# A change to a kernel

A Trainium2 kernel in raw Bass. Each change is traced through the code before it is run; then its result is given, and at the end why.

## The inputs

From the reference program:

~~~python
D_MODEL = 1024
BATCH = 1
SEQ = 512
DEPTH = 1
GRID_W = 64
CTX_LEN = 256
MIX_W = D_MODEL
GDN_W = MIX_W // 2
GDN_DK = 128
GDN_DV = 128
GDN_HEADS = GDN_W // GDN_DV
SSM_W = MIX_W - GDN_W
SSM_HEADDIM = 64
SSM_HEADS = SSM_W // SSM_HEADDIM
SSM_GROUPS = 2
SSM_STATE = 128
SHORT_CONV = 3
CHUNK = 64
D_FF = ((8 * D_MODEL // 3 + 127) // 128) * 128
FFN_CONV = 3
EPS = 1e-6
GDN_SPLITS = (GDN_HEADS * GDN_DK, GDN_HEADS * GDN_DK, GDN_HEADS * GDN_DV, GDN_W, 2 * GDN_HEADS, 2 * GDN_HEADS)
SSM_SPLITS = (SSM_W, SSM_W, SSM_GROUPS * SSM_STATE, SSM_GROUPS * SSM_STATE, 2 * SSM_HEADS)
IN_DIM = sum(GDN_SPLITS) + sum(SSM_SPLITS)
GDN_CONV_CH = 2 * GDN_HEADS * GDN_DK + GDN_HEADS * GDN_DV
SSM_CONV_CH = SSM_W + 2 * SSM_GROUPS * SSM_STATE
DEPTH_2 = 2
Q_BLOCK = 128
N_A = DEPTH_2 // 2
N_B = DEPTH_2 - N_A
ALPHA = (2.0 * DEPTH_2) ** 0.25
BETA = (8.0 * DEPTH_2) ** -0.25
A_HEAD_DIM = 64
A_HEADS = D_MODEL // A_HEAD_DIM
LORA_W = 64
LORA_A = 64
LORA_G = 128
def setup_inputs(seed=0):
    out = dict(first_inputs(seed))
    for name, value in second_inputs(seed + 1).items():
        if name != "x":
            out[name + "_2"] = value
    return out
def setup_inputs(seed=0):
    import zlib
    import numpy as np
    out = dict(_drawn_inputs(seed))
    spreads = {}
    factors = {'ctx': 3.745,
     'c_ctx': 5.155,
     'b_ada': 3.844,
     'norm1_g': 2.746,
     'gdn_norm_g': 6.624,
     'ssm_conv_b': 7.277,
     'ssm_D': 35.432,
     'ssm_norm_g': 4.793,
     'norm2_g': 3.63,
     'ffn_conv_b': 8.0,
     'a_w1_2': 8.0,
     'a_w2_2': 8.0,
     'a_a0_2': 7.003,
     'a_k_k_2': 19.452,
     'a_k_a_2': 5.488,
     'a_lnx_g_2': 5.904,
     'a_lnx_b_2': 8.0,
     'b_subln_g_2': 5.179}
    for name, (base, spread) in spreads.items():
        noise = np.random.default_rng([zlib.crc32(name.encode()), seed]).standard_normal(out[name].shape)
        drawn = base * np.exp(spread * noise) if base else spread * noise
        out[name] = jnp.asarray(drawn.astype(out[name].dtype))
    for name, factor in factors.items():
        out[name] = (out[name] * factor).astype(out[name].dtype)
    return out
~~~

## The kernel

This version passes the check below. Parts that the changes do not touch are left out, as marked.

~~~python
from collections import namedtuple
from contextlib import ExitStack
import numpy as np
import concourse.bass as bass
from concourse import mybir
F32 = mybir.dt.float32
ALU = mybir.AluOpType
ACT = mybir.ActivationFunctionType
AX = mybir.AxisListType
def named(**items):
    return namedtuple("Named", list(items))(**items)
class Program:
# ... lines 13 to 15 left out
P = 128
D = 1024
KD = D // P
SEQ = 512
CTX = 256
TOK = SEQ + CTX
# ... lines 22 to 25 left out
KF = DFF // P
# ... lines 27 to 35 left out
NEG = -1e30
RING = 3
# ... lines 38 to 66 left out
def bucket_onehot():
# ... lines 68 to 71 left out
    b = np.where(rel > 0, 16, 0) + np.where(n < 8, n, np.minimum(large, 15))
# ... lines 73 to 85 stand in the diff
    order += [(w, i) for w in ("w_r", "w_k") for i in range(2)] + [("lora", 0)] + [("w_v", i) for i in range(2)]
    order += [("w_o", i) for i in range(2)]
    order += [("mlp_up0", i) for i in range(8)] + [("mlp_down0", i) for i in range(8)]
    order += [("w_kv", i) for i in range(4)] + [("w_q", i) for i in range(2)]
    order += [("w_o2", i) for i in range(2)]
    order += [("mlp_up1", i) for i in range(8)] + [("mlp_down1", i) for i in range(8)]
    return order
def build(nc, t, out):
    g = Program(nc, t, out)
    with ExitStack() as ctx:
        def sb(name, n):
            return ctx.enter_context(nc.sbuf_tensor(name, [P, n], F32))
        def sem(name):
            return ctx.enter_context(nc.semaphore(name))
        ring = sb("weight_ring", RING * SLOT)
        g.slots = [ring[:, i * SLOT:(i + 1) * SLOT] for i in range(RING)]
# ... lines 102 to 107 left out
        g.psum = ctx.enter_context(nc.psum_tensor("psum", [P, 4096], F32))
        g.banks = [g.psum[:, 512 * i:512 * (i + 1)] for i in range(8)]
# ... lines 110 to 112 left out
        g.landed = [sem(f"weights_landed{i}") for i in range(RING)]
        g.acc_ready = sem("acc_ready")
        g.acc_free = sem("acc_free")
        g.ada_ready = sem("ada_ready")
        g.mod_staged = sem("mod_staged")
        g.mod_turned = sem("mod_turned")
# ... lines 119 to 125 stand in the diff
                g.release.append((g.ada_ready, adas))
            else:
                groups += {"lora": 3, "down_a": 1, "down_b": 1, "mlp_down0": 1, "mlp_down1": 1}.get(name, 4)
                g.release.append((g.acc_ready, groups))
        g.loaded = 0
        g.used = 0
        for stage in STAGES:
            stage(g)
def view(g, at, *shape):
    n = int(np.prod(shape))
    v = g.arena[:, at:at + n]
    assert at + n <= 35712, (at, n)
    if len(shape) == 2:
        v = v.rearrange("p (a b) -> p a b", b=shape[1])
    if len(shape) == 3:
        v = v.rearrange("p (a b c) -> p a b c", b=shape[1], c=shape[2])
    return v
# ... lines 143 to 150 left out
def stream_weights(g, sp, chunks, ahead=RING):
    end = min(g.used + chunks + ahead, len(g.order))
    for n in range(g.loaded, end):
        if n >= RING:
            sp.wait_ge(*g.release[n - RING])
        name, i = g.order[n]
        src = g.t[name][i]
        sp.dma_start(g.slots[n % RING][:, 0:src.shape[1]], src).then_inc(g.landed[n % RING], 16)
    g.loaded = end
def chunk_at(g, pe, n, kt, cols):
    pe.wait_ge(g.landed[n % RING], 16 * (n // RING + 1))
    return g.slots[n % RING][:, 0:kt * cols].rearrange("p (k m) -> p k m", k=kt)
# ... lines 163 to 167 left out
        for off, rhs, width in parts:
# ... lines 169 to 184 left out
def stage_norm1(g):
    nc = g.nc
    with ExitStack() as ctx:
# ... lines 188 to 194 left out
        cs = view(g, CS_AT, KD, 32)
# ... lines 196 to 199 left out
        with nc.Block() as block:
            @block.sync
            def _(sp):
                sp.dma_start(cv[:, :, :], g.t["cc"]).then_inc(s.cond_in, 16)
                sp.dma_start(xc[:, 0:4, :], g.t["xc"][:, 0:4, :]).then_inc(s.x_in, 16)
                sp.dma_start(g.consts[:, 0:FIRST_CONSTS], g.t["consts"][:, 0:FIRST_CONSTS]).then_inc(s.consts_in, 16)
# ... lines 206 to 214 stand in the diff
            def _(pe):
# ... lines 216 to 231 left out
            def _(act):
                act.wait_ge(s.cond_in, 16)
                act.wait_ge(s.padded, 1)
                act.activation(cs[:, :, 0:2], cv[:, :, :], ACT.Silu).then_inc(s.c_silu, 1)
# ... lines 236 to 247 left out
            def _(dve):
                dve.memset(cs[:, :, :], 0.0).then_inc(s.padded, 1)
# ... lines 250 to 272 left out
                dve.wait_ge(s.gain, 2)
# ... lines 274 to 279 stand in the diff
def first_gain(g, dve, gain, ks, done):
    part = gain[:, ks, :]
# ... lines 282 to 285 left out
CS_AT = SMALL_AT - 32 * KD
GAIN_AT = 33024
def mod_chunk(g, pe, n, i, cs):
    w = chunk_at(g, pe, n, KD, 512)
    bank = g.banks[7]
    cols = slice((i % 4) * P, (i % 4 + 1) * P)
    for k in range(KD):
        for j in range(4):
            mm = pe.matmul(bank[32 * j:32 * j + 32, cols], cs[:, k, :], w[:, k, j * P:(j + 1) * P],
                           start=(k == 0), stop=(k == KD - 1), skip_group_check=True)
    mm.then_inc(g.ada_ready, 1)
def mod_bank(g, part):
    return g.banks[7 if part == 2 else 6]
def mod_turn(g, pe, staged, part, blocks=range(4)):
# ... lines 300 to 302 left out
def mod_rows(g, part, blocks=slice(0, 4)):
# ... lines 304 to 306 left out
    bias = bcast(g.v.b_ada[:, 16 * part:16 * part + 16].rearrange("p (i j) -> p i j", j=4)[:, blocks], 3, [P, n, 4, 2])
# ... lines 308 to 310 left out
class Chain:
    def __init__(self, eng, sem):
        self.eng, self.sem, self.n = eng, sem, 0
    def __call__(self, ins):
        ins.then_inc(self.sem, 1)
        self.n += 1
        self.eng.wait_ge(self.sem, self.n)
# ... lines 318 to 321 left out
RAW_AT = 35712 - 192
# ... lines 323 to 328 stand in the diff
    for name, n, both, at in (("k", 4, 1, 4), ("v", 4, 1, 8), ("q", 4, 0, 0)):
        tiles += [(name, i, both, g.v.gdn_cw, 12, at + i, None) for i in range(n)]
    for name, n, both, at in (("xs", 4, 1, 0), ("B", 2, 1, 4), ("C", 2, 0, 6)):
        tiles += [(name, i, both, g.v.ssm_cw, 8, at + i, at + i) for i in range(n)]
# ... lines 333 to 338 left out
    cs = view(g, CS_AT, KD, 32)
# ... lines 340 to 348 left out
    jobs = [(*tok[i], c) for i, cs_ in ((0, range(6)), (1, range(4)), (2, range(6)), (3, range(3)), (1, (4, 5)), (3, (3, 4, 5)))
# ... lines 350 to 371 left out
    with ExitStack() as ctx:
        s = stage_sems(g, ctx, "consts_late", "mod_sum", "gain", "weighed", "h_done", "small_rows", "rows_out", "small_ready", "small_out", "centre", "tap", "conv_done",
                       "silu_done", "mod_done", "sq", "sums", "var", "root", "inv", "spread", "unit", "turned", "copied",
# ... lines 375 to 389 stand in the diff
                for j in range(4, 12):
                    c, done = late_ada(j), 10 * (j - 4)
                    w = g.slots[c % RING][:, :].rearrange("p (k n) -> p k n", k=KD)
                    pool.wait_ge(g.landed[c % RING], 16 * (c // RING + 1))
# ... lines 394 to 400 left out
            def _(pe):
                def first_products(w):
                    for k_ in range(KD):
                        pe.wait_ge(s.h_done, 2 * (k_ + 1))
                        for i in range(3):
                            for off, lo, width in ((0, CTX, SEQ), (1, 0, CTX)):
                                mm = pe.matmul(g.banks[2 * ((group0 + i) % 3) + off][:, 0:width], w[:, k_, i * P:(i + 1) * P],
                                               h[:, k_, lo:lo + width], start=(k_ == 0), stop=(k_ == KD - 1))
# ... lines 409 to 417 stand in the diff
                    if j == 8:
                        pe.wait_ge(g.mod_staged, 3)
                    pe.wait_ge(s.weighed, 10 * (j - 3))
                    w = g.slots[late_ada(j) % RING][:, 0:1024].rearrange("p (k n) -> p k n", k=2)
                    cols = slice((j % 4) * P, (j % 4 + 1) * P)
                    for k_ in (0, 1):
                        for q_ in range(4):
# ... lines 425 to 431 stand in the diff
                    for off, lo, width in ((0, CTX, SEQ), (1, 0, CTX))[:1 + tiles[i][2]]:
                        for k_ in range(KD):
                            mm = pe.matmul(g.banks[2 * (group % 3) + off][:, 0:width], w[:, k_, (i % 4) * P:(i % 4 + 1) * P],
                                           h[:, k_, lo:lo + width], start=(k_ == 0), stop=(k_ == KD - 1))
                    mm.then_inc(g.acc_ready, 1)
# ... lines 437 to 501 left out
                def gate_totals():
                    pe.wait_ge(s.unit, 8)
                    pe.wait_ge(s.cum_exp, 5)
                    for r, h_ in enumerate(halves):
                        pe.matmul(g.banks[5 + r][:, 0:48].rearrange("p (c n) -> p c n", c=NC), g.c.ones[h_, :],
                                  g_decay[h_, :, :], start=True, stop=True).then_inc(s.cum, 1)
                def turns(first, end):
# ... lines 509 to 525 stand in the diff
                            norm_sums(1)
                        if (i, m) == (5, 0):
# ... lines 528 to 545 left out
                        if (i, m) == (6, 2):
                            turns(19, 23)
# ... lines 548 to 555 stand in the diff
                        pe.wait_ge(s.small_out, 1)
# ... lines 557 to 565 left out
            def _(act):
                for k_ in range(KD):
                    if k_ == 4:
                        act.wait_ge(s.gain, 2)
                    for side, lo, hi in ((1, 0, CTX), (0, CTX, TOK)):
                        act.activation(h[:, k_, lo:hi], h[:, k_, lo:hi], ACT.Identity,
                                       bias=g.mod[:, k_, side:side + 1],
                                       scale=gain[:, k_, side:side + 1]).then_inc(s.h_done, 1)
                def silu_of(i):
                    name, m, both = tiles[i][0:3]
                    act.wait_ge(s.conv_done, i + 1)
                    width = TOK if both else SEQ
                    act.activation(dst[name][:, m, :], acc[:, i % 3, 0:width], ACT.Silu).then_inc(s.silu_done, 1)
                def small_rows():
                    act.wait_ge(s.small_rows, 1)
                    act.activation(raw_rows[:, 0, :], g.banks[6][:, 0:P], ACT.Copy).then_inc(s.rows_out, 1)
                    act.activation(raw_rows[0:64, 1, :], g.banks[7][0:64, 0:P], ACT.Copy).then_inc(s.rows_out, 1)
                def small_tokens():
                    act.wait_ge(s.small_ready, 1)
                    act.activation(raw[:, :, :], g.banks[6][:, 256:448].rearrange("p (c n) -> p c n", c=NC),
                                   ACT.Copy).then_inc(s.small_out, 1)
                def softplus():
# ... lines 588 to 590 left out
                    act.activation(sp_[:, :, 0:24], az[:, :, 0:24], ACT.Exp, scale=-1.0).then_inc(s.small_a, 1)
                    act.activation(neg_a, g.v.a_log, ACT.Exp).then_inc(s.small_a, 1)
                    act.wait_ge(s.small_a, 3)
                    act.activation(sp_[:, :, 0:24], sp_[:, :, 0:24], ACT.Ln, bias=1.0).then_inc(s.small_a, 1)
# ... lines 595 to 604 left out
                def copy_turned(first, end):
                    for j in range(first, end):
# ... lines 607 to 612 left out
                        act.activation(to[:, c, :], g.banks[1 + 2 * (j % 2)][:, 0:n * P], ACT.Copy).then_inc(s.copied, 1)
# ... lines 614 to 623 left out
                for i, (name, m, both, cw, step, at, cb) in enumerate(tiles[:n_conv]):
# ... lines 625 to 627 left out
                    for off, lo, width in sides(both):
                        bias = g.v.ssm_cb[:, cb:cb + 1] if cb is not None else 0.0
                        act.activation(acc[:, i % 3, lo:lo + width], g.banks[2 * ((group0 + i) % 3) + off][:, 0:width],
                                       ACT.Identity, bias=bias,
                                       scale=cw[:, step + at:step + at + 1]).then_inc(s.centre, 1)
# ... lines 633 to 667 left out
            def _(dve):
# ... lines 669 to 695 left out
                def take_sums(b):
                    first, end, at = batches[b]
                    scale = float(P) if b == 2 else 1.0
# ... lines 699 to 710 left out
                def take_turned(j):
                    to, src, n, c = jobs[j]
                    dve.wait_ge(s.turned, j + 1)
                    if j == 10:
                        dve.wait_ge(s.spread, 8)
                        dve.wait_ge(s.small_v, 8)
                        dve.wait_ge(s.gates, 3)
                    dve.tensor_copy(to[:, c, :], g.banks[1 + 2 * (j % 2)][:, 0:n * P]).then_inc(s.taken, 1)
# ... lines 719 to 762 left out
                inverse_norms()
# ... lines 764 to 772 stand in the diff
                dve.tensor_tensor(g_tail[:, :, :], g_tail[:, :, :], g_beta[:, :, :], ALU.mult).then_inc(s.tails, 1)
                dve.wait_ge(s.tails, 2)
# ... lines 775 to 781 stand in the diff
def turned_halves(ap, lvl, which):
# ... lines 783 to 815 left out
def stage_mixers(g):
# ... lines 817 to 828 left out
    ltm = [view(g, 7168 + 512 * i, 8, 64) for i in range(2)]
    t, xs = view(g, 8192, 8, 64), view(g, 8704, 8, 64)
    tt = [view(g, 9216 + 512 * i, 8, 64) for i in range(2)]
    tte, X, kde = view(g, 10240, 8, 64), view(g, 10752, 4, P), view(g, 11264, 2, 4, P)
    r0, r2 = g.slots[0], g.slots[2]
    wt = r0[:, 0:1024].rearrange("p (q b n) -> p q b n", q=2, b=8)
    S = [r0[:, 1024 + 1024 * i:2048 + 1024 * i].rearrange("p (b n) -> p b n", b=8) for i in (0, 1)]
    qd = r0[:, 3072:4096].rearrange("p (d h n) -> p d h n", d=2, h=4)
    gms = r2[:, 0:1024].rearrange("p (h n) -> p h n", h=8)
    hs = [r2[:, 512 * d:512 * d + 512] for d in (0, 1)]
    mts = [r0[:, 3072:4096].rearrange("p (h n) -> p h n", h=8), r2[:, 1024:2048].rearrange("p (h n) -> p h n", h=8)]
    tmp = r2[:, 1024:1536]
    dtx = [r2[:, 2048 + 512 * d:2560 + 512 * d].rearrange("p (h n) -> p h n", h=8) for d in (0, 1)]
# ... lines 842 to 857 left out
    def masked(i, lvl):
# ... lines 859 to 867 left out
    with ExitStack() as ctx:
# ... lines 869 to 871 left out
        with nc.Block() as block:
# ... lines 873 to 876 left out
            def _(pool):
# ... lines 878 to 905 left out
                def tt_init(i):
                    pool.wait_ge(s.ltm, masked(i, 0))
# ... lines 908 to 1184 left out
            def _(act):
# ... lines 1186 to 1190 left out
                def keys_scaled(i):
                    if i >= 1:
                        act.wait_ge(s.p, 8 * i)
                    for d in (0, 1):
                        for head in range(4):
                            b = 4 * d + head
                            act.activation(kde[:, d, head, :], k_tok[:, VISIT[d][i], head * P:(head + 1) * P], ACT.Copy,
                                           scale=g_tail[:, i, b:b + 1]).then_inc(s.kde, 1)
# ... lines 1199 to 1402 left out
def rms_act(g, act, s, inv, dst, gain, bias):
    act.wait_ge(s.var, 1)
    act.activation(inv, inv, ACT.Sqrt).then_inc(s.root, 1)
    for k in range(KD):
        act.wait_ge(s.scaled, k + 1)
        act.activation(dst[:, k, :], dst[:, k, :], ACT.Identity, bias=bias(k) if bias else 0.0,
                       scale=gain(k)).then_inc(s.normed, 1)
# ... lines 1410 to 1425 left out
    chunk0, group0 = g.used, g.groups
# ... lines 1427 to 1577 left out
    half = SEQ // 2
# ... lines 1579 to 1583 left out
    p1, u2, v = (view(g, FFN_P1_AT + 512 * i, 2, half) for i in range(3))
# ... lines 1585 to 1589 left out
    ALL = UP + 8
    chunk0, group0 = g.used, g.groups
# ... lines 1592 to 1629 left out
                def product(c, i, left, right):
                    up, r = c < UP, c if c < UP else UP + (c - UP) // 2
                    first, last = up or (c - UP) % 2 == 0, up or (c - UP) % 2 == 1
                    if first and r >= 1:
                        if i == 0:
                            pe.wait_ge(s.p1, r)
                        elif i == 6:
                            pe.wait_ge(g.acc_free, free_groups(r))
                        elif i == 5 and r > UP:
                            pe.wait_ge(s.added, 3 * (r - UP))
                        else:
                            pe.wait_ge(s.took, 6 * (r - 1) + (0, 1, 3, 5, 2, 6)[i])
                    for pair in ((0, 1) if up else (0,)):
                        for j in range(depth(c)):
                            if c == 0 and pair == 0 and i < 2:
                                pe.wait_ge(s.normed, 4 * i + j + 1)
                            mm = pe.matmul(g.banks[i][:, pair * half:(pair + 1) * half], left[:, j, pair * P:(pair + 1) * P],
                                           right(j), start=first and j == 0, stop=last and j == depth(c) - 1)
                    if i < 6:
                        mm.then_inc(s.prod, 1)
                    else:
                        mm.then_inc(g.acc_ready, 4 if up else 1)
# ... lines 1652 to 1922 left out
    chunk0, group0 = g.used, g.groups
    near, far = slice(0, HALF), slice(HALF, SEQ)
    side = [view(g, V_AT + 1024 * n, 4, HALF) for n in range(4)]
    s1 = view(g, 20480, 4, 256)
    p1, u2, v_ = (view(g, 21504 + 512 * n, 2, HALF) for n in range(3))
# ... lines 1928 to 1971 left out
                def product(c, i, left, right):
                    if c == 1:
                        if i != 1:
                            pe.wait_ge(g.acc_free, group0 + 4)
                    elif i == 0:
                        pe.wait_ge(s.p1, c - 1)
                    elif i == 6:
                        pe.wait_ge(g.acc_free, group0 + 4 * c)
                    else:
                        pe.wait_ge(s.took, 6 * (c - 2) + (0, 1, 3, 5, 2, 6)[i])
                    for pair in (0, 1):
                        cols = slice(pair * P, (pair + 1) * P)
                        for j in range(4):
                            mm = pe.matmul(g.banks[i][:, pair * HALF:(pair + 1) * HALF], left[:, j, cols], right[:, j, :],
                                           start=j == 0, stop=j == 3)
                    if i < 6:
                        mm.then_inc(s.prod, 1)
                    else:
                        mm.then_inc(g.acc_ready, 4)
# ... lines 1991 to 2200 left out
    prod, e_inv, e_t, ysq = sig, ls, lr, ls
# ... lines 2202 to 2217 left out
        both = psum[:, :].rearrange("p (b n) -> p b n", b=8)[:, first:first + step + 1:step, :]
# ... lines 2219 to 2849 left out
NORM_STAT_AT, SQUARE_AT, SHIFT_AT, FIRST_AT, TOTAL_AT = 12288, 12800, 13824, 14336, 14464
# ... lines 2851 to 2861 left out
def residual_product(g, src, begun=(), three=(0, 2, 4)):
# ... lines 2863 to 2865 left out
    total, power = view(g, TOTAL_AT, SEQ), view(g, TOTAL_AT + SEQ, SEQ)
    chunk0, group0 = g.used, g.groups
    quarters = range(4)
    banks = [g.banks[three[m % 3]] for m in range(KD)]
# ... lines 2870 to 2958 left out
HEAD_SEMS = ("var", "root", "inv", "mean_all", "inv_all", "centred", "scaled", "normed")
# ... lines 2960 to 2966 left out
def head_act(g, act, s, n):
# ... lines 2968 to 2970 left out
    for k in range(KD):
        act.wait_ge(s.scaled, k + 1)
        act.activation(x[:, k, :], x[:, k, :], ACT.Identity, bias=g.v.ln_b[:, 8 * n + k:8 * n + k + 1],
                       scale=g.v.ln_g[:, 8 * n + k:8 * n + k + 1]).then_inc(s.normed, 1)
# ... lines 2975 to 2996 left out
HALF = SEQ // 2
def mlp(g, norm):
# ... lines 2999 to 3003 left out
    p1, u2, v = (view(g, at, 2, HALF) for at in (MLP_P1_AT, MLP_U2_AT, MLP_V_AT))
    chunk0, group0 = g.used, g.groups
    UP, ALL = 8, 16
# ... lines 3007 to 3011 left out
    total, power = ([at[:, HALF * h:HALF * h + HALF] for h in (0, 1)] for at in (g.c.lvl, g.c.scan))
# ... lines 3013 to 3023 left out
    with ExitStack() as ctx:
# ... lines 3025 to 3036 left out
        with nc.Block() as block:
# ... lines 3038 to 3041 left out
            def _(pe):
                def product(c, i, left, right):
                    up, r = c < UP, c if c < UP else UP + (c - UP) // 2
                    first, last = up or c % 2 == 0, up or c % 2 == 1
                    if first and r >= 1:
                        if i == 0:
                            pe.wait_ge(s.p1, r)
                        elif i == 6:
                            pe.wait_ge(g.acc_free, free_groups(r))
                        elif i == 5 and r > UP:
                            pe.wait_ge(s.added, 3 * (r - UP))
                        else:
                            pe.wait_ge(s.took, 6 * (r - 1) + (0, 1, 3, 5, 2, 6)[i])
                    for pair in ((0, 1) if up else (0,)):
                        k = 4 if up else 8
                        for j in range(k):
                            if c == 0 and pair == 0 and i < 2:
                                pe.wait_ge(s.normed, 4 * i + j + 1)
                            mm = pe.matmul(g.banks[i][:, pair * HALF:(pair + 1) * HALF], left[:, j, pair * P:(pair + 1) * P],
                                           right(j), start=first and j == 0, stop=last and j == k - 1)
                    if i < 6:
                        mm.then_inc(s.prod, 1)
                    else:
                        mm.then_inc(g.acc_ready, 4 if up else 1)
# ... lines 3066 to 3095 left out
                for c in range(ALL):
                    a11, a12, a21, a22, s1 = quads(c)
                    landed(pe, c)
                    if c < UP:
                        b11, b21, b22 = (lambda j: x[:, j, lo]), (lambda j: x[:, 4 + j, lo]), (lambda j: x[:, 4 + j, hi])
                        r1, r2, r3, r4 = (lambda j, t=t: t[:, j, :] for t in up_t)
                    else:
# ... lines 3103 to 3106 left out
                        r1, r2, r4 = (lambda j: t1[:, j0 + j, :]), (lambda j: t2[:, j0 + j, :]), (lambda j: t4_of(j0 + j))
# ... lines 3108 to 3197 left out
            def _(dve):
# ... lines 3199 to 3202 left out
                def up_first(c):
                    dve.wait_ge(s.p1, c + 1)
                    dve.wait_ge(s.prod, 6 * c + (2 if c else 3))
                    dve.tensor_tensor(rows_of(c, 0)[:, :, lo], half_bank(1), p1, ALU.add).then_inc(s.took, 1)
                def up_others(c):
                    dve.wait_ge(s.prod, 6 * c + 5)
                    dve.tensor_tensor(u2, half_bank(4), p1, ALU.add).then_inc(s.took, 1)
# ... lines 3210 to 3238 left out
                def down_first(m):
# ... lines 3240 to 3243 left out
                    dve.wait_ge(s.p1, r + 1)
                    dve.tensor_tensor(x[:, m, lo], x[:, m, lo], p1[:, 0, :], ALU.add).then_inc(s.added, 1)
                def down_others(m):
# ... lines 3247 to 3249 left out
                    dve.tensor_tensor(u2_, g.banks[4][:, lo], p1[:, 0, :], ALU.add).then_inc(s.took, 1)
# ... lines 3251 to 3272 left out
                def add_up(m):
                    for n in range(4 * m, 4 * m + 4):
                        h = parts[n][1]
                        if m > 0 or n >= 2:
                            if m == 0:
                                dve.wait_ge(s.shifted, 4)
                            else:
                                part_ready(dve, n)
                                dve.wait_ge(s.total, n - 3)
                            dve.tensor_tensor(total[h], total[h] if m else part(n - 2), part(n), ALU.add).then_inc(s.total, 1)
# ... lines 3283 to 3333 left out
Q_AT, PROB_AT, REV_AT, O_AT = 0, 12288, 16384, 28160
LAM_AT = 32256
NH = 8
NEAR = 2 * P
SCALE = 64 ** -0.5
QKV_SIDE_AT = (20480, 21504, 22528, 13312)
QKV_S1_AT, QKV_P1_AT = 14336, 29696
def stage_qkv(g):
# ... lines 3342 to 3344 left out
    rev = view(g, REV_AT, NH, NEAR)
# ... lines 3346 to 3351 left out
    p1, u2, v_ = (view(g, QKV_P1_AT + 512 * n, 2, HALF) for n in range(3))
    chunk0, group0 = g.used, g.groups
    ALL = 6
# ... lines 3355 to 3357 left out
    def landed(eng, c):
        eng.wait_ge(g.landed[(chunk0 + c) % RING], 16 * ((chunk0 + c) // RING + 1))
    def values(c):
        return c in (2, 3)
    def out_part(c, half, toks):
        if values(c):
            return v[:, 2 * toks:2 * toks + 2, 512 * half + 256 * (c - 2):512 * half + 256 * (c - 2) + 256]
        rows_ = (k if c < 2 else q)[:, 4 * half + 2 * (c % 2):4 * half + 2 * (c % 2) + 2, :]
# ... lines 3366 to 3372 stand in the diff
                sp.dma_start(onehot[0:32, :], g.t["onehot"]).then_inc(s.tables, 16)
                sp.dma_start(table[0:32, :], g.t["rel_bias"]).then_inc(s.tables, 16)
                sp.wait_ge(s.line_sb, 2)
                sp.dma_start(rel, line[0:NH, :]).then_inc(s.line_out, 16)
                sp.wait_ge(s.line_out, 16)
                sp.dma_start(rev[:, :, :], windows).then_inc(s.rev, 16)
                stream_weights(g, sp, ALL)
                sp.wait_ge(s.rev, 16)
            @block.tensor
            def _(pe):
                def product(c, i, left, right):
                    if c >= 1:
                        if i == 0:
                            pe.wait_ge(s.p1, c)
                        elif i == 6:
                            pe.wait_ge(g.acc_free, group0 + 4 * c)
                        else:
                            pe.wait_ge(s.took, 6 * (c - 1) + (0, 1, 3, 5, 2, 6)[i])
                    elif i == 6:
                        pe.wait_ge(s.line_sb, 2)
                    for pair in (0, 1):
                        cols = slice(pair * P, (pair + 1) * P)
                        for j in range(4):
                            if c == 0 and pair == 0 and i < 2:
                                pe.wait_ge(s.normed, 4 * i + j + 1)
                            bank = g.banks[i][:, pair * HALF:(pair + 1) * HALF]
                            if values(c):
                                mm = pe.matmul(bank, right[:, j, cols], left[:, j, :], start=j == 0, stop=j == 3)
                            else:
                                mm = pe.matmul(bank, left[:, j, cols], right[:, j, :], start=j == 0, stop=j == 3)
                    if i < 6:
                        mm.then_inc(s.prod, 1)
                    else:
                        mm.then_inc(g.acc_ready, 4)
                def bias_line():
                    pe.wait_ge(s.tables, 32)
# ... lines 3409 to 3414 stand in the diff
                    a11, a12, a21, a22, s1 = quads(c)
                    landed(pe, c)
# ... lines 3417 to 3426 stand in the diff
                    pe.wait_ge(s.w_sums, 4 * c + 2)
# ... lines 3428 to 3437 stand in the diff
                    pe.wait_ge(s.w_sums, 4 * c + 4)
                    product(c, 6, a12, b22)
# ... lines 3440 to 3468 left out
            def _(act):
                head_act(g, act, s, 1)
                act.wait_ge(s.line, 1)
                act.activation(line[0:NH, 0:512], g.banks[6][0:NH, :], ACT.Copy).then_inc(s.line_sb, 1)
                act.activation(line[0:NH, 512:640], g.banks[7][0:NH, 0:128], ACT.Copy).then_inc(s.line_sb, 1)
                for c in range(ALL):
                    act.wait_ge(s.prod, 6 * c + 1)
# ... lines 3476 to 3482 stand in the diff
            @block.vector
            def _(dve):
                chain = Chain(dve, s.chain)
# ... lines 3486 to 3492 stand in the diff
                        dve.wait_ge(s.took, 6 * c)
                        dve.wait_ge(g.acc_free, group0 + 4 * c)
                    dve.wait_ge(s.p1, c + 1)
                    dve.wait_ge(s.prod, 6 * c + (2 if c else 3))
                    add(c, out_part(c, 0, 0), 1, p1).then_inc(s.took, 1)
                    dve.wait_ge(s.prod, 6 * c + 5)
                    add(c, u2, 4, p1).then_inc(s.took, 1)
# ... lines 3500 to 3524 left out
                dve.tensor_reduce(lam[:, 0:2], lprod[:, :, :], AX.X, ALU.add).then_inc(s.lam, 1)
                for c in range(1, ALL):
# ... lines 3527 to 3530 left out
                        chain(dve.tensor_scalar(lam[:, 3:4], lam[:, 2:3], -LAMBDA_INIT, None, ALU.add))
# ... lines 3532 to 3538 stand in the diff
    g.groups += 4 * ALL
HEADS_OUT = [(k_, m) for m in range(3) for k_ in range(4)]
HEADS_BANKS = (0, 2, 3)
def stage_attention(g):
    nc = g.nc
    q, k, v = view(g, Q_AT, KD, SEQ), view(g, K_AT, KD, SEQ), view(g, V_AT, 4, D)
    rev, o, out = view(g, REV_AT, NH, NEAR), view(g, O_AT, NH, 4, P), view(g, Q_AT, KD, SEQ)
# ... lines 3546 to 3548 left out
    lam, gain = view(g, LAM_AT + 3, 1), view(g, LAM_AT + 4, 1)
    units = [(h, i) for h in range(NH) for i in range(4)]
# ... lines 3551 to 3556 stand in the diff
            turns["unit", it - 3] = len(turns)
        if early <= it < early + 4:
            turns["head", it - early] = len(turns)
    for h in range(4, NH):
        turns["head", h] = len(turns)
    with ExitStack() as ctx:
        s = stage_sems(g, ctx, "gain", "chain", "scores", "top", "max", "exp", "attn", "turned", "copied", "values", "sq",
                       "oev", "var", "root", "rinv", "scaled")
        with nc.Block() as block:
            @block.sync
            def _(sp):
                stream_weights(g, sp, 0)
            @block.tensor
            def _(pe):
                def scores(u):
# ... lines 3572 to 3586 stand in the diff
                    pe.wait_ge(s.attn, u + 1)
# ... lines 3588 to 3610 left out
                def early_out(times):
                    w = chunk_at(g, pe, g.used, KD, 512)
                    for k_, m in ahead[:times]:
                        pe.wait_ge(s.exp, 2 * n - (0 if m else 2))
# ... lines 3615 to 3630 left out
                for h in range(4, NH):
                    turn_head(h)
            @block.scalar
            def _(act):
# ... lines 3635 to 3646 stand in the diff
                    act.wait_ge(s.turned, t + 1)
                    if u >= 2:
                        act.wait_ge(s.values, u - 1)
                    act.activation(turned[u % 2][:, 0:i + 1, :],
                                   g.banks[4 + t % 2][:, 0:(i + 1) * P].rearrange("p (j n) -> p j n", n=P),
                                   ACT.Copy).then_inc(s.copied, 1)
                def square(u):
# ... lines 3654 to 3657 left out
                    act.activation(junk, o[:, h, i, :], ACT.Square,
                                   accum_out=power[:, u:u + 1]).then_inc(s.sq, 1)
                def root(half):
                    act.wait_ge(s.var, half + 1)
                    part = var[:, 16 * half:16 * half + 16]
                    act.activation(part, part, ACT.Sqrt).then_inc(s.root, 1)
                def head_out(h):
                    t = turns["head", h]
                    act.wait_ge(s.turned, t + 1)
                    act.activation(out[:, h, :], g.banks[4 + t % 2][:, :], ACT.Copy, scale=gain).then_inc(s.copied, 1)
# ... lines 3668 to 3684 left out
            def _(dve):
                chain = Chain(dve, s.chain)
                dve.tensor_scalar(gain, g.v.subln, 1.0 - LAMBDA_INIT, None, ALU.mult).then_inc(s.gain, 1)
# ... lines 3688 to 3697 stand in the diff
                    dve.wait_ge(s.exp, 2 * (u + 1))
# ... lines 3699 to 3701 left out
                    p0, p1 = prob[u % 4][:, 0, 0:width], prob[u % 4][:, 1, 0:width]
                    dve.scalar_tensor_tensor(p0, p1, coef[:, u:u + 1], p0, ALU.mult, ALU.add).then_inc(s.attn, 1)
# ... lines 3704 to 3707 left out
                def variance(half):
                    part = slice(16 * half, 16 * half + 16)
                    dve.wait_ge(s.sq, 16 * (half + 1))
# ... lines 3711 to 3713 left out
                def inverse(half):
                    part = slice(16 * half, 16 * half + 16)
                    dve.wait_ge(s.root, half + 1)
                    dve.reciprocal(var[:, part], var[:, part]).then_inc(s.rinv, 1)
                def scale(h):
# ... lines 3719 to 3741 left out
def stage_last_norm(g):
    x = view(g, X_AT, KD, SEQ)
    with ExitStack() as ctx:
        s = stage_sems(g, ctx, *HEAD_SEMS)
# ... lines 3746 to 3784 left out
def layout(i):
    w_in = i["w_in"][0]
# ... lines 3787 to 3808 left out
    return dict(
# ... lines 3810 to 3813 left out
        ada=tiled(i["w_ada"][0], 512), w_in=tiled(np.concatenate([k, v, q, xs, bc, zg, zs], 1), 512),
# ... lines 3815 to 3834 left out
~~~

## The check

Each version is built for the chip and then run in the instruction-level simulator with its race detector on. The run must end, and the outputs must be finite and agree with the reference within bounds. A version can fail by a data race, a semaphore race, a deadlock, NaN or inf, wrong values, a read of memory that it has not written, or a refusal by the build. The simulator fills memory that was never written with NaN and refuses most reads of bytes that still belong to an earlier tile.

## Change 1, to the kernel above

~~~diff
--- before.py
+++ after.py
@@ -73,13 +73,11 @@
     assert (b[rel <= -P] == 15).all()
     rows = np.arange(32)[:, None]
     return np.ascontiguousarray((rows == b[None, :]).astype(np.float32) - (rows == 15))
-LATE_ADAS = ((4,), (5,), (6,), (7,), (8,), (9,), (10, 11))
 def weight_order():
-    order = [("ada", 0), ("ada", 2), ("w_in", 0), ("ada", 1), ("ada", 3)]
-    for i, adas in enumerate(LATE_ADAS):
-        if i:
-            order.append(("w_in", i))
-        order += [("ada", j) for j in adas]
+    order = [("ada", j) for j in (0, 2, 1, 3, 4, 5)]
+    for i in range(2, 7):
+        order += [("w_in", i), ("ada", i + 4)]
+    order.append(("ada", 11))
     order += [("w_out", i) for i in range(2)]
     order += [("gate_up", i) for i in range(DFF // 256)]
     order += [(part, i) for i in range(4) for part in ("down_a", "down_b")]
@@ -119,7 +117,8 @@
         g.stored = sem("output_stored")
         g.groups = 0
         g.order = weight_order()
-        g.release, groups, adas = [], 0, 0
+        g.early_landed = [sem(f"early_landed{i}") for i in (0, 1)]
+        g.release, groups, adas = [], 8, 0
         for name, i in g.order:
             if name == "ada":
                 adas += 1
@@ -206,9 +205,11 @@
                 sp.dma_start(xc[:, 4:8, :], g.t["xc"][:, 4:8, :]).then_inc(s.x_rest, 16)
                 stream_weights(g, sp, 2, 0)
                 sp.dma_start(g.vecs[:, :], g.t["vecs"]).then_inc(s.vecs_in, 16)
+                sp.dma_start(early_weights(g, 0), g.t["w_in"][0].rearrange("p (k n) -> p k n", k=KD)).then_inc(g.early_landed[0], 16)
                 stream_weights(g, sp, 3, 0)
                 sp.dma_start(small[:, :, :], g.t["w_small"]).then_inc(s.small_in, 16)
-                stream_weights(g, sp, 5, 0)
+                stream_weights(g, sp, 4, 0)
+                sp.dma_start(early_weights(g, 1), g.t["w_in"][1].rearrange("p (k n) -> p k n", k=KD)).then_inc(g.early_landed[1], 16)
                 sp.wait_ge(s.vecs_in, 16)
                 sp.wait_ge(s.small_in, 16)
             @block.tensor
@@ -274,6 +275,9 @@
                 dve.wait_ge(s.scaled, KD)
         g.h = h
         g.used += 2
+EARLY_AT = (17408, 26624)
+def early_weights(g, i):
+    return view(g, EARLY_AT[i], KD, 512)
 def stage_columns(g, dve, first):
     both = [ap[:, :].rearrange("p (i t n) -> p i t n", i=2, t=2)[:, :, first, :] for ap in (g.mod_staging, g.banks[7])]
     return dve.tensor_copy(*both)
@@ -323,6 +327,7 @@
 VISIT = (tuple(range(NC)), tuple(reversed(range(NCX))) + tuple(reversed(range(NCX, NC))))
 def stat(g, name, *shape):
     return view(g, STAT_AT + STATS_AT[name][0], *shape)
+LATE_SUMS_AFTER = ((1, 0), (1, 2), (2, 1), (4, 0), (5, 0), (6, 0), (6, 1), (6, 2))
 def stage_in_proj(g):
     nc = g.nc
     tiles = []
@@ -375,15 +380,15 @@
                        "taken", "small_v", "small_a", "gates", "cum", "cum_exp", "tails")
         chunk0, group0 = g.used, g.groups
         def w_in_at(i):
-            return chunk0 + (2 + 2 * i if i else 0)
+            return chunk0 + 2 * i
         def late_ada(j):
-            return chunk0 + (16 if j == 11 else 2 * j - 5)
+            return chunk0 + (2 if j == 4 else 14 if j == 11 else 2 * j - 7)
         with nc.Block() as block:
             @block.sync
             def _(sp):
-                stream_weights(g, sp, 5, 0)
+                stream_weights(g, sp, 3, 0)
                 sp.dma_start(g.consts[:, FIRST_CONSTS:NCONST], g.t["consts"][:, FIRST_CONSTS:NCONST]).then_inc(s.consts_late, 16)
-                stream_weights(g, sp, 17, 1)
+                stream_weights(g, sp, 15, 1)
                 sp.wait_ge(s.consts_late, 16)
             @block.gpsimd
             def _(pool):
@@ -409,9 +414,9 @@
                             if k_ == KD - 1:
                                 mm.then_inc(g.acc_ready, 1)
                         if k_ == 1:
-                            mod_chunk(g, pe, chunk0 + 1, 1, cs)
+                            mod_chunk(g, pe, chunk0, 1, cs)
                         if k_ == 2:
-                            mod_chunk(g, pe, chunk0 + 2, 3, cs)
+                            mod_chunk(g, pe, chunk0 + 1, 3, cs)
                             pe.wait_ge(g.mod_staged, 2)
                             mod_turn(g, pe, staged, 0, (1, 3))
                 def late_sums(j):
@@ -425,7 +430,7 @@
                             mm = pe.matmul(g.banks[7][32 * q_:32 * q_ + 32, cols], g.c.ones[:, 0:32], w[:, k_, q_ * P:(q_ + 1) * P],
                                            start=(k_ == 0), stop=(k_ == 1), skip_group_check=True)
                     mm.then_inc(g.ada_ready, 1)
-                def product(n, w, i):
+                def product(w, i):
                     group = group0 + i
                     if i >= 3:
                         pe.wait_ge(g.acc_free, group - 2)
@@ -509,17 +514,20 @@
                     for j in range(first, end):
                         turn(j)
                 for i in range(7):
-                    n = w_in_at(i)
-                    w = chunk_at(g, pe, n, KD, 512)
+                    if i < 2:
+                        pe.wait_ge(g.early_landed[i], 16)
+                        w = early_weights(g, i)
+                    else:
+                        w = chunk_at(g, pe, w_in_at(i), KD, 512)
                     if i == 0:
                         first_products(w)
                         small_products()
                     for m in range(0 if i else 3, 4):
-                        product(n, w, 4 * i + m)
+                        product(w, 4 * i + m)
                         if i == 0:
                             small_turned()
-                        elif m == 1:
-                            late_sums(3 + i)
+                        if (i, m) in LATE_SUMS_AFTER:
+                            late_sums(4 + LATE_SUMS_AFTER.index((i, m)))
                         if (i, m) == (4, 2):
                             norm_sums(0)
                         if (i, m) == (4, 3):
@@ -548,8 +556,6 @@
                         if (i, m) == (6, 3):
                             gate_totals()
                             turns(23, len(jobs))
-                            late_sums(10)
-                            late_sums(11)
                             pe.wait_ge(g.mod_staged, 4)
                             mod_turn(g, pe, staged, 2)
                     if i == 4:
@@ -764,9 +770,11 @@
                 for i in range(len(rows)):
                     unit(i)
                 decays()
-                for j in range(10, len(jobs)):
+                for j in range(10, 19):
                     take_turned(j)
                 stage_modulation(12)
+                for j in range(19, len(jobs)):
+                    take_turned(j)
                 dve.wait_ge(s.cum_exp, 5)
                 dve.wait_ge(s.small_v, 8)
                 dve.tensor_tensor(dte[:, :, :], dte[:, :, :], dt[:, :, :], ALU.mult).then_inc(s.tails, 1)
@@ -775,7 +783,7 @@
                 add_modulation(2)
                 dve.wait_ge(s.taken, len(jobs) - 10)
                 dve.wait_ge(s.mod_done, 2)
-        g.used += 17
+        g.used += 15
         g.groups += 28
 def half_blocks(ap, lvl, which):
     return ap.rearrange("p (x t m) -> p x t m", t=2, m=1 << lvl)[:, :, which, :]
@@ -3366,7 +3374,7 @@
         return rows_[:, :, (lo, hi)[toks]]
     with ExitStack() as ctx:
         s = stage_sems(g, ctx, "tables", "line", "line_sb", "line_out", "rev", "masked", "chain", "lam", "lam_exp", "w_sums", "side",
-                       "prod", "p1", "took", *HEAD_SEMS)
+                       "prod", "p1", "took", "near", "near_out", *HEAD_SEMS)
         with nc.Block() as block:
             @block.sync
             def _(sp):
@@ -3409,6 +3417,15 @@
                     pe.matmul(g.banks[6][0:NH, :], table[0:32, :], onehot[0:32, 0:512], start=True, stop=True)
                     pe.matmul(g.banks[7][0:NH, 0:128], table[0:32, :], onehot[0:32, 512:640],
                               start=True, stop=True).then_inc(s.line, 1)
+                def near_bias(c, pair):
+                    if c < ALL - 1:
+                        return
+                    if pair == 0:
+                        pe.wait_ge(s.masked, 1)
+                    else:
+                        pe.wait_ge(s.near_out, pair)
+                    pe.matmul(g.banks[7][:, :], g.c.flip, rev[:, 2 * pair:2 * pair + 2, :].rearrange("p h n -> p (h n)"),
+                              start=True, stop=True).then_inc(s.near, 1)
                 head_pe(g, pe, s)
                 b11, b21, b22 = x[:, 0:4, lo], x[:, 4:8, lo], x[:, 4:8, hi]
                 for c in range(ALL):
@@ -3417,10 +3434,12 @@
                     product(c, 0, a11, b11)
                     if c > 0:
                         product(c, 1, a12, b21)
+                    near_bias(c, 0)
                     pe.wait_ge(s.w_sums, 4 * c + 1)
                     if c == 0:
                         pe.wait_ge(s.side, 1)
                     product(c, 2, s1, side[0])
+                    near_bias(c, 1)
                     if c == 0:
                         product(c, 1, a12, b21)
                         bias_line()
@@ -3428,10 +3447,12 @@
                     if c == 0:
                         pe.wait_ge(s.side, 2)
                     product(c, 3, a21, side[2])
+                    near_bias(c, 2)
                     pe.wait_ge(s.w_sums, 4 * c + 3)
                     if c == 0:
                         pe.wait_ge(s.side, 3)
                     product(c, 4, a11, side[1])
+                    near_bias(c, 3)
                     if c == 0:
                         pe.wait_ge(s.side, 4)
                     product(c, 5, a22, side[3])
@@ -3476,7 +3497,12 @@
                     if c >= 1:
                         act.wait_ge(s.took, 6 * (c - 1) + 2)
                     act.activation(p1.rearrange("p a n -> p (a n)"), g.banks[0][:, :], ACT.Copy,
-                                   scale=1.0 if c < 4 else SCALE).then_inc(s.p1, 1)
+                                   scale=1.0 if c < 4 else -SCALE).then_inc(s.p1, 1)
+                    if c == ALL - 1:
+                        for pair in range(NH // 2):
+                            act.wait_ge(s.near, pair + 1)
+                            act.activation(rev[:, 2 * pair:2 * pair + 2, :].rearrange("p h n -> p (h n)"), g.banks[7][:, :], ACT.Copy,
+                                           scale=-1.0).then_inc(s.near_out, 1)
                     if c == 1:
                         act.wait_ge(s.lam, 1)
                         act.activation(lam[:, 0:2], lam[:, 0:2], ACT.Exp).then_inc(s.lam_exp, 1)
@@ -3486,7 +3512,7 @@
                 def add(c, out, bank, other):
                     both = g.banks[bank][:, :].rearrange("p (a n) -> p a n", a=2)
                     if c >= 4:
-                        return dve.scalar_tensor_tensor(out, both, SCALE, other, ALU.mult, ALU.add)
+                        return dve.scalar_tensor_tensor(out, both, -SCALE, other, ALU.mult, ALU.add)
                     return dve.tensor_tensor(out, both, other, ALU.add)
                 def take(c):
                     if c >= 1:
@@ -3532,7 +3558,7 @@
                     if c == 3:
                         dve.wait_ge(s.rev, 16)
                         dve.memset(rev[64:128, :, NEAR - 64:NEAR], NEG).then_inc(s.masked, 1)
-                dve.wait_ge(s.masked, 1)
+                dve.wait_ge(s.near_out, NH // 2)
                 dve.wait_ge(g.acc_free, group0 + 4 * ALL)
                 dve.wait_ge(s.took, 6 * ALL)
     g.used += ALL
@@ -3551,6 +3577,7 @@
     n = len(units)
     top = view(g, LAM_AT + 8, n, 2)
     sum0, sum1, ratio, coef, power, var = (view(g, LAM_AT + 8 + 2 * n + n * j, n) for j in range(6))
+    far = view(g, LAM_AT + 8 + 8 * n, n, 2)
     turns, early = {}, 24
     for it in range(n + 3):
         if it >= 3:
@@ -3572,15 +3599,12 @@
                     h, i = units[u]
                     width = (i + 1) * P
                     banks = [g.banks[2 * (u % 2) + m][:, 0:width] for m in (0, 1)]
-                    if u >= 2:
-                        pe.wait_ge(s.exp, 2 * (u - 1))
-                    near = min(width, NEAR)
                     for m in (0, 1):
+                        if u >= 2:
+                            pe.wait_ge(s.exp, 2 * (u - 2) + m + 1)
                         half = slice(64 * m, 64 * m + 64)
-                        pe.matmul(banks[m], q[half, h, i * P:(i + 1) * P], k[half, h, 0:width], start=True, stop=False)
-                    for m in (0, 1):
-                        pe.matmul(banks[m][:, width - near:width], g.c.flip, rev[:, h, NEAR - near:NEAR],
-                                  start=False, stop=True).then_inc(s.scores, 1)
+                        pe.matmul(banks[m], q[half, h, i * P:(i + 1) * P], k[half, h, 0:width], start=True,
+                                  stop=True).then_inc(s.scores, 1)
                 def turn(u):
                     h, i = units[u]
                     t = turns["unit", u]
@@ -3635,12 +3659,12 @@
                 def exponentials(u):
                     h, i = units[u]
                     width = (i + 1) * P
-                    act.wait_ge(s.max, u + 1)
                     if u >= 4:
                         act.wait_ge(s.turned, turns["unit", u - 4] + 1)
                     for m, total in ((0, sum0), (1, sum1)):
+                        act.wait_ge(s.max, 2 * u + m + 1)
                         act.activation(prob[u % 4][:, m, 0:width], g.banks[2 * (u % 2) + m][:, 0:width], ACT.Exp,
-                                       bias=top[:, u, m:m + 1], accum_out=total[:, u:u + 1]).then_inc(s.exp, 1)
+                                       bias=top[:, u, m:m + 1], scale=-1.0, accum_out=total[:, u:u + 1]).then_inc(s.exp, 1)
                 def copy_turned(u):
                     h, i = units[u]
                     t = turns["unit", u]
@@ -3688,10 +3712,17 @@
                 def maxima(u):
                     h, i = units[u]
                     both = g.psum[:, 1024 * (u % 2):1024 * (u % 2) + 1024].rearrange("p (m n) -> p m n", m=2)
+                    width = (i + 1) * P
+                    near = min(width, NEAR)
                     dve.wait_ge(s.scores, 2 * (u + 1))
-                    dve.tensor_reduce(top[:, u, :], both[:, :, 0:(i + 1) * P], AX.X, ALU.max).then_inc(s.top, 1)
-                    dve.wait_ge(s.top, u + 1)
-                    dve.tensor_scalar(top[:, u, :], top[:, u, :], -1.0, None, ALU.mult).then_inc(s.max, 1)
+                    if width > near:
+                        dve.tensor_reduce(far[:, u, :], both[:, :, 0:width - near], AX.X, ALU.min).then_inc(s.top, 1)
+                        dve.wait_ge(s.top, 2 * h + i - 1)
+                    for m in (0, 1):
+                        part = both[:, m, width - near:width]
+                        dve.tensor_tensor_reduce(part, part, rev[:, h, NEAR - near:NEAR], 1.0,
+                                                 far[:, u, m:m + 1] if width > near else -NEG, ALU.add, ALU.min,
+                                                 top[:, u, m:m + 1]).then_inc(s.max, 1)
                 def difference(u):
                     h, i = units[u]
                     width = (i + 1) * P
~~~

### Trace

1. Hunks, in order.
   - `weight_order`: w_in 0 and 1 leave the ring; new ada/w_in interleave.
   - `early_landed` semaphores; release group count starts at 8.
   - norm1 sync queue: two direct DMAs into `early_weights`; `stream_weights` 5 becomes 4.
   - `EARLY_AT = (17408, 26624)`.
   - `LATE_SUMS_AFTER`; `w_in_at`, `late_ada`, stream counts 3 and 15; chunk indices of `mod_chunk`.
   - product loop and late sums moved; DVE jobs split at 19; `g.used += 15`.
   - qkv: `near_bias` on bank 7, ACT writes `rev` back negated, q scaled by `-SCALE`.
   - attention: `far`, one score matmul per m, `tensor_tensor_reduce`, Exp with `scale=-1.0`, new `max` and `top` counts.

2. Chunk indices. The new order is 0 ada0, 1 ada2, 2 ada1, 3 ada3, 4 ada4, 5 ada5, 6 w_in2, 7 ada6, 8 w_in3, 9 ada7, 10 w_in4, 11 ada8, 12 w_in5, 13 ada9, 14 w_in6, 15 ada10, 16 ada11, 17 w_out0. norm1 adds 2, so chunk0 = 2. `w_in_at` gives 6 for i=2 and 14 for i=6, both right. `late_ada` gives 4, 5, 7, 9, 11, 13, 15, 16 for j=4..11, all right. `mod_chunk(chunk0, 1)` is index 2 = ada1; `chunk0 + 1` is ada3. Used becomes 17, which is w_out0.

3. Release counts. w_in0 and w_in1 still produce eight `acc_ready` groups, though no ring entry counts them. `groups` starting at 8 makes w_in2 release at 12, after product 11. The ada entries stay in the order in which PE increments `ada_ready`: 0, 2, 1, 3, 4 and on. Those counts agree.

4. Can the ring deadlock? Each load waits on the entry three back.
   - Index 3 waits ada_ready 1, index 4 waits 2, index 5 waits 3 (inside `first_products`), index 6 waits 4.
   - Index 8 (w_in3) waits ada5, summed after (1,2).
   - Index 10 (w_in4) waits ada6, after (2,1).
   - Index 12 (w_in5) waits ada7, after (4,0), before (5,0).
   - Index 14 (w_in6) waits ada8, after (5,0).
   - Index 15 (ada10) waits group 24, the end of w_in5, and is used after (6,1). Index 16 waits ada9, after (6,0), and is used after (6,2).

   Every wait is met by earlier PE work, so the ring closes.

5. DVE against PE at the tail. `jobs` has 6+4+6+3+2+3 = 24 entries. `stage_modulation(12)` now sits between takes 18 and 19. PE calls `late_sums(11)` right after product (6,2), ahead of `turns(19, 23)` in the same pass. So ada_ready 12 does not depend on take 19, and `mod_staged` 4 is awaited after turn 23. That order has no cycle.
   `late_sums(8)` still waits `mod_staged` 3, now after (5,0) rather than (5,1). The DVE place of that staging is left out; the sums it needs, j=4..7, come no later than (4,0). No printed line makes a cycle.

6. Bank 7 during the moved sums. The sums of j=4 come after (1,0), past `small_turned` of i=0 and past `mod_staged` 2 in `first_products`. Turns use banks 1 and 3, `gate_totals` 5 and 6. The bank already had to hold sums from 8 to 11 across those sections, and moving 9 to 11 earlier adds no printed writer. PE writes its own bank in order.

7. Early weights. Each view is 8*512 = 4096 words: 17408 to 21504 and 26624 to 30720, under 35712. The DMAs write with 16 on their own semaphores; PE does `pe.wait_ge(g.early_landed[i], 16)`. Who else owns those bytes in norm1, and which in_proj outputs land there before PE finishes w_in1 at (1,3)? The addresses of `h`, `xc`, the conv outputs and the token copies are left out. This cannot be closed here and remains the main open risk; the second DMA in particular is issued after index 3, while norm1 temporaries may still live.

8. Signs in qkv. Chunks 4 and 5 are q. `p1` takes `-SCALE`, and `add` computes bank * `-SCALE` + other, so `u2` and the outputs made through `add` are uniformly negated. The evacuations at 3500 to 3524 are left out in part; those printed all go through `add`.

9. `near_bias`, c = 5 only. Pair 0 waits `masked` 1; the DVE raises it at c == 3 after its own wait on `rev` 16. Bank 7's previous readers were ACT's line copies, awaited by PE through `line_sb` 2 before product (0,6). Products use banks 0 to 6, so bank 7 is free. The matmul is [128,512] fp32, one bank. ACT waits `near` pair+1, reads bank 7, writes the two heads of `rev` PE has just consumed. PE waits `near_out` pair before overwriting the bank. Is there a cycle? ACT reaches the loop after p1 of c=5, needing prod 31 from product (5,0) and took 26; PE's pair 1 comes after product 2. None. DVE waits `near_out` 4 at the end, covering the attention reads of `rev`.

10. Attention arithmetic. Bank = -s; `rev` = -(flip @ window), the same product PE used to accumulate. `part` = -(s + bias); masked entries are +1e30. The min is -max, so `top` is directly the bias, and Exp of -part + top is exp(s - max). The far region has no bias in either version, and its min seeds the reduction; for i<2 the seed is `-NEG` = 1e30. Values agree.

11. Counts. `top` rises only for i = 2 and 3: at i=2 the total is 2h+1, at i=3 2h+2, which equals `2 * h + i - 1`. `max` rises twice per unit; ACT waits `2 * u + m + 1`. `scores` still rises twice. PE waits exp `2 * (u - 2) + m + 1`, which is unit u-2, same m, same bank; that exp follows the DVE max on the bank.

12. Bank collisions. The PSUM page of the Trainium skill says two engines may not touch the same bank and quadrant at once. While ACT reads bank m=0, DVE works on m=1 only, since the far reduction over both banks was awaited on `top`. PE writing m=0 for u overlaps ACT on m=1 of u-2: other bank. `early_out` waits exp 62 or 64, still after the last uses.

13. Operand legality. `tensor_tensor_reduce` takes one PSUM input and one SBUF input; the same page permits at most one tensor input from PSUM and says pointer scalars do not count. The fp32 write into PSUM is 4 bytes. `far[:, u, m:m + 1]` is a [P,1] operand. The Trainium skill does not say the builder's argument order; the positions read as scale, seed, op0, op1, accumulator, consistently.

14. `far` lies at 32256+8+256 = 32520 to 32584, past `var`, which ends at 32520, and past `o`, which ends at 32256. The addresses of `turned`, `junk` and x are left out.

15. Weighing: counts, signs and bank orders all close. The riskiest new access is the early DMA into 17408 and 26624; its read is closed by `pe.wait_ge(g.early_landed[i], 16)`, its neighbours are unseen. A race there would be the first failure. The forecast is a pass.

Verdict before the run: it passes the check (chance of passing: 75 in 100).

### Result

The version failed with a data race.

~~~text
RaceCondition: Single-core race (core 0)
WRITE(weight_ring) without proper synchronization with prior op WRITE(weight_ring) that updates weights_landed2 to 96, but this WRITE only waited on weights_landed2 >= 80. The prior op is SDMA packets on HWDGE queue of SP (qSPDynamicHW) engines 0,1,2,3,4,5,6,7,8,9,10,11,12,13,14,15 (#26 on engine 0).
Prior Instruction I-322 :  SP DMACopy wait:S[acc_ready]>=28 out=[dt.float32@weight_ring_set+8192:[[12288, 128], [1, 4096]]] in=[dt.float32@in_w_out_set:[[4096, 128], [1, 4096]]] queue=qSPDynamicHW mode=Copy oob_is_err=True cce_op=AluOpType.bypass single_packet=False ant_dge_precooked=True  update:S[weights_landed2]+=16
Current Instruction I-1777 :  PL TensorTensor out=[dt.float32@weight_ring_set+8192:[[12288, 128], [1, 512]]] in=[dt.float32@consts_sb_set+1152:[[3648, 128], [0, 4], [1, 128]], dt.float32@arena_set+34868:[[35712, 128], [1, 4], [0, 128]]] op=AluOpType.mult  update:S[gms_3]++1
~~~

## Trying a fix

The message sets the SP load of `in_w_out_set` into `weight_ring` at 8192, which raises `weights_landed2` to 96, against a Pool multiply into 512 columns at 8192, ordered only after 80. 8192 is slot 2, and 96 is its sixth load, index 17. The old order had 19 entries before w_out 0, so `stream_weights(g, sp, 17, 1)` prefetched index 19 into slot 1, and the mixers used slots 0 and 2 as scratch. The new `weight_order` has 17, so `stream_weights(g, sp, 15, 1)` loads w_out 0 into slot 2, under `gms`. Waiting would still overwrite the weights. The scratch can move by the same rotation: old slot 0 becomes 1, old slot 2 becomes 0. The other printed slot uses take the index modulo `RING`.

~~~diff
--- before.py
+++ after.py
@@ -839,5 +839,5 @@
     tt = [view(g, 9216 + 512 * i, 8, 64) for i in range(2)]
     tte, X, kde = view(g, 10240, 8, 64), view(g, 10752, 4, P), view(g, 11264, 2, 4, P)
-    r0, r2 = g.slots[0], g.slots[2]
+    r0, r2 = g.slots[1], g.slots[0]
     wt = r0[:, 0:1024].rearrange("p (q b n) -> p q b n", q=2, b=8)
     S = [r0[:, 1024 + 1024 * i:2048 + 1024 * i].rearrange("p (b n) -> p b n", b=8) for i in (0, 1)]
~~~

Slots 1 and 0 last held indices 16 and 15, both used up in the input projection, while slot 2 keeps w_out 0. The rotation also keeps the old relation to w_out 1, which now goes to slot 0 where `r2` lies. Sizes and offsets inside a slot stay. The risks are a left-out line that names a slot by a constant, and the later attention changes, which the race may have hidden. A pass is likelier than not. Chance of passing: 80 in 100.

The patched version passed the check.

The pass confirms that the scratch on slots 1 and 0 no longer meets the prefetched weight, with change 1 otherwise kept; the patched version was not run on a chip. The patch cures the fault: it adds no wait and gives up no overlap or part of the change. Its slot numbers are constants, so another change in the entry count would need them recomputed. The change's other hunks were only tested together.

## Why change 1 failed

The deciding rule is `g.slots[n % RING]` in `stream_weights`: the entry count before a weight fixes its slot. With `g.used` at 2, `stream_weights(g, sp, 15, 1)` ends at 18, so the input projection also loads index 17, which is w_out 0, into slot 2. Before the change the prefetched w_out 0 lay in slot 1, so the slot number kept it apart from the scratch in slots 0 and 2. By the code, a chip would be harmed too (not run): whichever write comes last, weight and scratch share bytes.

The trace in hindsight. Step 2 had the deciding number, which holds, and stopped: "Used becomes 17, which is w_out0." It never reduced 17 modulo 3, nor asked who else uses that slot. Step 4 followed the loads only to index 16 and said "so the ring closes", though `stream_weights(g, sp, 15, 1)` reaches index 17. It tested for deadlock, not for who owns the bytes.

Step 6 is wrong in a detail: before the change `late_sums(10)` and `late_sums(11)` came after `gate_totals()` and the last turns, so bank 7 did not hold those two sums across them. This was not the reported fault.

No step visited `r0, r2 = g.slots[0], g.slots[2]` in `stage_mixers`, a printed line that the change leaves alone. Set beside the slots of the old and the new index, it shows the collision before any run.

Step 7 named the early weight buffers as the main open risk. The patched version keeps them unchanged and passes, so they were not the reported fault.

To carry over. When a change alters how many entries pass through a weight ring, recompute the slot of every prefetched entry, including those for the next stage, and compare it with each fixed slot that later code borrows as scratch.
